# Rebalancing SBUF slots between the general scratch tag and the convolution product tag in a two-layer trunk kernel

A Trainium2 kernel in Tile, reviewed for correctness before it was run.

## The reference

~~~python
import math
import jax, jax.numpy as jnp
from jax import lax
import numpy as np
D_MODEL = 1024
BATCH = 1
SEQ = 512
DEPTH = 2
HEAD_DIM = 64
SC_WIDTH = 512
SC_TAPS = 3
DA_HEADS = 8
DA_WIDTH = DA_HEADS * HEAD_DIM
DA_PAIRS = ((128, 1), (512, 4), (2048, 16))
CC_WIDTH = 512
CC_TAPS = 31
SB_HEADS = 8
SB_WIDTH = SB_HEADS * HEAD_DIM
BLOCK_Q = 128
D_FF = 2816
FFN_TAPS = 3
REL_BUCKETS = 32
REL_MAX_DIST = 2048
EPS = 1e-6
N_EVEN = (DEPTH + 1) // 2
N_ODD = DEPTH // 2
EVEN_IN = 3 * SC_WIDTH + 3 * DA_WIDTH
EVEN_MIX = SC_WIDTH + DA_WIDTH
ODD_IN = 2 * CC_WIDTH + 3 * SB_WIDTH
ODD_MIX = CC_WIDTH + SB_WIDTH
kernel_name = "hybrid_shortconv_dilated_conformer_stickbreak"
def rms_norm(x, g):
    xf = x.astype(jnp.float32)
    y = xf * lax.rsqrt(jnp.mean(xf * xf, axis=-1, keepdims=True) + EPS)
    return (y * g.astype(jnp.float32)).astype(x.dtype)
def layer_norm(x, g, b):
    xf = x.astype(jnp.float32)
    mu = jnp.mean(xf, axis=-1, keepdims=True)
    var = jnp.mean(jnp.square(xf - mu), axis=-1, keepdims=True)
    y = (xf - mu) * lax.rsqrt(var + EPS) * g.astype(jnp.float32) + b.astype(jnp.float32)
    return y.astype(x.dtype)
def causal_dwconv(x, w):
    taps, c = w.shape
    return lax.conv_general_dilated(
        x, w[:, None, :].astype(x.dtype), window_strides=(1,),
        padding=((taps - 1, 0),), dimension_numbers=("NWC", "WIO", "NWC"),
        feature_group_count=c)
def t5_bucket(dist):
    max_exact = REL_BUCKETS // 2
    d = jnp.maximum(dist, 1).astype(jnp.float32)
    large = max_exact + (jnp.log(d / max_exact) / math.log(REL_MAX_DIST / max_exact)
                         * (REL_BUCKETS - max_exact)).astype(jnp.int32)
    large = jnp.minimum(large, REL_BUCKETS - 1)
    return jnp.where(dist < max_exact, dist, large)
def dilated_branch(q, k, v, span, dilation, rel_bias):
    b, s, h, dh = q.shape
    L = s // dilation
    n = b * dilation
    def to_sub(t):
        return jnp.swapaxes(t.reshape(b, L, dilation, h, dh), 1, 2).reshape(n, L, h, dh)
    def from_sub(t):
        t = t.reshape((b, dilation, L) + t.shape[3:])
        return jnp.swapaxes(t, 1, 2).reshape((b, s) + t.shape[3:])
    qs, ks, vs = to_sub(q), to_sub(k), to_sub(v)
    bq = math.gcd(BLOCK_Q, L)
    nb = L // bq
    kp = jnp.pad(ks, ((0, 0), (span, 0), (0, 0), (0, 0)))
    vp = jnp.pad(vs, ((0, 0), (span, 0), (0, 0), (0, 0)))
    idx = jnp.arange(nb)[:, None] * bq + jnp.arange(bq + span)[None, :]
    kb = kp[:, idx]
    vb = vp[:, idx]
    qb = qs.reshape(n, nb, bq, h, dh)
    logits = jnp.einsum("nbqhd,nbkhd->nbhqk", qb, kb) / math.sqrt(dh)
    rel = jnp.arange(bq)[:, None] - jnp.arange(bq + span)[None, :] + span
    valid = ((rel >= 0) & (rel <= span))[None] & ((idx - span) >= 0)[:, None, :]
    bias = rel_bias.astype(jnp.float32)[t5_bucket(jnp.clip(rel, 0, span) * dilation)]
    logits = logits + jnp.transpose(bias, (2, 0, 1))[None, None]
    logits = jnp.where(valid[None, :, None], logits, -jnp.inf)
    m = jnp.max(logits, axis=-1)
    p = jnp.exp(logits - m[..., None])
    den = jnp.sum(p, axis=-1)
    u = jnp.einsum("nbhqk,nbkhd->nbqhd", p, vb)
    m = jnp.transpose(m, (0, 1, 3, 2))
    den = jnp.transpose(den, (0, 1, 3, 2))
    return from_sub(u), from_sub(m), from_sub(den)
def stick_breaking(q, k, v):
    b, s, h, dh = q.shape
    nb = s // BLOCK_Q
    qb = jnp.moveaxis(q.reshape(b, nb, BLOCK_Q, h, dh), 1, 0)
    kpos = jnp.arange(s)
    def one_block(args):
        qi, start = args
        z = jnp.einsum("bqhd,bkhd->bhqk", qi, k) / math.sqrt(dh)
        qpos = start + jnp.arange(BLOCK_Q)
        before = (kpos[None, :] < qpos[:, None])[None, None]
        log_beta = jax.nn.log_sigmoid(z)
        log_rest = jnp.where(before, log_beta - z, 0.0)
        later = lax.cumsum(log_rest, axis=3, reverse=True) - log_rest
        a = jnp.where(before, jnp.exp(log_beta + later), 0.0)
        return jnp.einsum("bhqk,bkhd->bqhd", a, v)
    o = lax.map(one_block, (qb, jnp.arange(nb) * BLOCK_Q))
    return jnp.moveaxis(o, 0, 1).reshape(b, s, h, dh)
def even_mixer(h, w_in, w_out, w_sc, rel_bias):
    b, s, _ = h.shape
    p = h @ w_in
    o1 = SC_WIDTH
    o3 = 3 * SC_WIDTH
    gate_b, gate_c, xa, q, k, v = jnp.split(
        p, [o1, 2 * o1, o3, o3 + DA_WIDTH, o3 + 2 * DA_WIDTH], axis=-1)
    y_a = gate_b * causal_dwconv(gate_c * xa, w_sc)
    heads = lambda t: t.reshape(b, s, DA_HEADS, HEAD_DIM).astype(jnp.float32)
    q, k, v = heads(q), heads(k), heads(v)
    outs = [dilated_branch(q, k, v, win // dil, dil, rel_bias) for win, dil in DA_PAIRS]
    u = jnp.stack([o[0] for o in outs])
    m = jnp.stack([o[1] for o in outs])
    den = jnp.stack([o[2] for o in outs])
    wgt = jnp.exp(m - jnp.max(m, axis=0, keepdims=True))
    o = jnp.einsum("gbsh,gbshd->bshd", wgt, u) / jnp.sum(wgt * den, axis=0)[..., None]
    y_b = o.reshape(b, s, DA_WIDTH).astype(h.dtype)
    return jnp.concatenate([y_a, y_b], axis=-1) @ w_out
def odd_mixer(h, w_in, w_out, w_cc, b_cc, ln_g, ln_b):
    b, s, _ = h.shape
    p = h @ w_in
    c2 = 2 * CC_WIDTH
    a, gate, q, k, v = jnp.split(
        p, [CC_WIDTH, c2, c2 + SB_WIDTH, c2 + 2 * SB_WIDTH], axis=-1)
    g = a * jax.nn.sigmoid(gate)
    g = causal_dwconv(g, w_cc) + b_cc.astype(g.dtype)
    y_c = jax.nn.silu(layer_norm(g, ln_g, ln_b))
    heads = lambda t: t.reshape(b, s, SB_HEADS, HEAD_DIM).astype(jnp.float32)
    y_d = stick_breaking(heads(q), heads(k), heads(v)).reshape(b, s, SB_WIDTH).astype(h.dtype)
    return jnp.concatenate([y_c.astype(h.dtype), y_d], axis=-1) @ w_out
def conv_ffn(h, w_up, w_conv, b_conv, w_down):
    g, u = jnp.split(h @ w_up, 2, axis=-1)
    g = causal_dwconv(g, w_conv) + b_conv.astype(g.dtype)
    return (jax.nn.silu(g) * u) @ w_down
def setup_inputs(seed: int = 0) -> dict:
    key = jax.random.key(seed)
    ks = jax.random.split(key, 20)
    nrm = lambda k, shape, scale: jax.random.normal(k, shape, jnp.float32) * scale
    return {
        "x": nrm(ks[0], (BATCH, SEQ, D_MODEL), 1.0),
        "norm_g": 1.0 + nrm(ks[1], (DEPTH, 4, D_MODEL), 0.05),
        "rel_bias": nrm(ks[2], (REL_BUCKETS, DA_HEADS), 0.5),
        "w_in_even": nrm(ks[3], (N_EVEN, D_MODEL, EVEN_IN), D_MODEL ** -0.5),
        "w_out_even": nrm(ks[4], (N_EVEN, EVEN_MIX, D_MODEL), EVEN_MIX ** -0.5),
        "w_sc": nrm(ks[5], (N_EVEN, SC_TAPS, SC_WIDTH), SC_TAPS ** -0.5),
        "w_in_odd": nrm(ks[6], (N_ODD, D_MODEL, ODD_IN), D_MODEL ** -0.5),
        "w_out_odd": nrm(ks[7], (N_ODD, ODD_MIX, D_MODEL), ODD_MIX ** -0.5),
        "w_cc": nrm(ks[8], (N_ODD, CC_TAPS, CC_WIDTH), CC_TAPS ** -0.5),
        "b_cc": nrm(ks[9], (N_ODD, CC_WIDTH), 0.02),
        "ln_cc_g": 1.0 + nrm(ks[10], (N_ODD, CC_WIDTH), 0.05),
        "ln_cc_b": nrm(ks[11], (N_ODD, CC_WIDTH), 0.02),
        "w_up": nrm(ks[12], (DEPTH, D_MODEL, 2 * D_FF), D_MODEL ** -0.5),
        "w_ffn_conv": nrm(ks[13], (DEPTH, FFN_TAPS, D_FF), FFN_TAPS ** -0.5),
        "b_ffn_conv": nrm(ks[14], (DEPTH, D_FF), 0.02),
        "w_down": nrm(ks[15], (DEPTH, D_FF, D_MODEL), D_FF ** -0.5),
    }
def reference(x, norm_g, rel_bias, w_in_even, w_out_even, w_sc, w_in_odd, w_out_odd,
              w_cc, b_cc, ln_cc_g, ln_cc_b, w_up, w_ffn_conv, b_ffn_conv, w_down):
    for layer in range(DEPTH):
        h = rms_norm(x, norm_g[layer, 0])
        if layer % 2 == 0:
            i = layer // 2
            mix = even_mixer(h, w_in_even[i], w_out_even[i], w_sc[i], rel_bias)
        else:
            i = layer // 2
            mix = odd_mixer(h, w_in_odd[i], w_out_odd[i], w_cc[i], b_cc[i], ln_cc_g[i], ln_cc_b[i])
        x = x + rms_norm(mix, norm_g[layer, 1])
        h = rms_norm(x, norm_g[layer, 2])
        x = x + rms_norm(conv_ffn(h, w_up[layer], w_ffn_conv[layer], b_ffn_conv[layer], w_down[layer]),
                         norm_g[layer, 3])
    return x
_drawn_inputs = setup_inputs
def setup_inputs(seed=0):
    import zlib
    import numpy as np
    out = dict(_drawn_inputs(seed))
    spreads = {}
    factors = {'b_cc': 3.66, 'ln_cc_b': 7.483, 'b_ffn_conv': 3.616}
    for name, (base, spread) in spreads.items():
        noise = np.random.default_rng([zlib.crc32(name.encode()), seed]).standard_normal(out[name].shape)
        drawn = base * np.exp(spread * noise) if base else spread * noise
        out[name] = __import__('jax').numpy.asarray(drawn.astype(out[name].dtype))
    for name, factor in factors.items():
        out[name] = (out[name] * factor).astype(out[name].dtype)
    return out
~~~

## The kernel before

This version deadlocked:

~~~text
DeadlockException: Deadlock detected!
Tile wh1209_6983 (needed by I-6986, InstTensorCopy from kernel.py::118) is waiting for a slot of tag 'wh' of pool 'wpool' (bufs=6); all of that tag's slots are held by wh1081_6358, wh1084_6364, wh1087_6370, wh1192_6859, wh1196_6887, wh1205_6949.
Tile wr1222_7008 (needed by I-7011, InstDMACopy from kernel.py::127) is waiting for a slot of tag 'wr' of pool 'wpool' (bufs=4); all of that tag's slots are held by wr1208_6982, wr1211_6988, wr1216_6996, wr1219_7002.
Tile qsum1108_6441 (needed by I-6442, InstTensorTensor from kernel.py::711) is waiting for a slot of tag 't2' of pool 'tmp' (bufs=6); all of that tag's slots are held by b1098_6412, lsq1104_6430, lsq1105_6433, lsq1106_6436, lsq1107_6439, yt1050_6239.
If the tiles on a line above must be live at the same time, raise bufs= for their tag or give some of them another tag.
  line 875, in kernel: with _tile.TileContext(nc, schedule_with_timeline_sim=True) as tc:
~~~

~~~python
import math
from contextlib import ExitStack
import concourse.bass as bass
import concourse.tile as tile
from concourse import mybir
from concourse.masks import make_identity
from concourse._compat import with_exitstack
F32 = mybir.dt.float32
F32R = mybir.dt.float32r
BF16 = mybir.dt.bfloat16
AF = mybir.ActivationFunctionType
ALU = mybir.AluOpType
PSUM = bass.MemoryType.PSUM
DRAM = bass.MemoryType.DRAM
P = 128
S = 512
NT = S // P
D = 1024
KD = D // P
DFF = 2816
NF = DFF // P
ROUNDS = ((0, 8), (8, 7), (15, 7))
NH = 8
HD = 64
EPS = 1e-6
NEG = -1e30
TW = 640
NB_T4 = 25
NB_T2 = 6
NB_RBC = 2
NB_WR = 4
NB_WH = 6
NWARM = 10
NG = 2
NPART = 3
LN_AT = (("a", 4, 0), ("a", 4, 2), ("a", 4, 3), ("a", 5, 2), ("a", 6, 0))
C_AT = 1
Q_EVEN = (2, 1.5, 1.5, 1.5, 1.5, 1.5, 1.5, 1.4)
Q_ODD = (3.5, 3, 1, 1, 1, 1, 1, 1)
PRE_FILL = 6
POOL_CONV = (1, 3)
NB_CP = 3
W_PRE = (0.8, 0.45)
W_UNIT = (1.5, 1.6)
MANUAL = {mybir.EngineType.PE}
VO_NG = 0
VO_SC = VO_NG + 64
VO_CC = VO_SC + 12
VO_BCC = VO_CC + 124
VO_LNG = VO_BCC + 4
VO_LNB = VO_LNG + 4
VO_FC = VO_LNB + 4
VO_FB = VO_FC + 132
VW = VO_FB + 44
@with_exitstack
def trunk_kernel(ctx, tc, xT, vecs, relb, onehot, lnc, maskb,
                 w1e, wve, woe, w1o, wvo, woo, wup, wd0, wd1, wd2, outT):
    nc = tc.nc
    wdn = (wd0, wd1, wd2)
    cpool = ctx.enter_context(tc.tile_pool(name="cpool", bufs=1))
    wpool = ctx.enter_context(tc.tile_pool(name="wpool", bufs=1))
    big = ctx.enter_context(tc.tile_pool(name="big", bufs=1))
    tmp = ctx.enter_context(tc.tile_pool(name="tmp", bufs=1))
    sml = ctx.enter_context(tc.tile_pool(name="sml", bufs=4))
    psd = ctx.enter_context(tc.tile_pool(name="psd", bufs=1, space=PSUM))
    dram = ctx.enter_context(tc.tile_pool(name="dram", bufs=1, space=DRAM))
    cnt = [0]
    last_v = [None]
    last_a = [None]
    def nm(s):
        cnt[0] += 1
        return f"{s}{cnt[0]}"
    def T4(shape=(P, 2, S), dt=F32R, n="t4"):
        return big.tile(list(shape), dt, tag="t4", name=nm(n), bufs=NB_T4)
    def T2(n="t2", shape=(P, S), dt=F32):
        return tmp.tile(list(shape), dt, tag="t2", name=nm(n), bufs=NB_T2)
    def PB(n="ps"):
        return psd.tile([P, S], F32, tag="ps", name=nm(n), bufs=8)
    def SM(n, w=NT):
        return sml.tile([P, w], F32, tag=n, name=nm(n))
    def vc(i):
        return vec[:, i:i + 1]
    HV = ((0, 0, S // 2), (1, S // 2, S))
    warm = cpool.tile([P, S], BF16, name="warm")
    nc.gpsimd.memset(warm, 0.0)
    wps = PB("warm")
    for _ in range(NWARM):
        nc.tensor.matmul(wps, warm[:, 0:P], warm, start=True, stop=True)
    vec = cpool.tile([P, VW], F32, name="vec")
    nc.scalar.dma_start(vec, vecs)
    x_t = [cpool.tile([P, S], F32, name=f"x{k}") for k in range(KD)]
    def load_x(ks):
        for k in ks:
            nc.sync.dma_start(x_t[k], xT[k])
    ident = cpool.tile([P, P], F32, name="ident")
    make_identity(nc, ident)
    identb = cpool.tile([P, P], BF16, name="identb")
    nc.vector.tensor_copy(identb, ident)
    onesd = cpool.tile([P, 1], F32, name="onesd")
    nc.vector.memset(onesd, 1.0 / D)
    onesc = cpool.tile([P, 1], F32, name="onesc")
    nc.vector.memset(onesc, 1.0 / 512)
    mhalf = cpool.tile([P, NT], F32, name="mhalf")
    nc.vector.memset(mhalf, -0.5)
    rb_sb = cpool.tile([32, NH], F32, name="rb_sb")
    nc.gpsimd.dma_start(rb_sb, relb)
    oh_sb = T4((32, TW), F32, "oh")
    nc.gpsimd.dma_start(oh_sb, onehot)
    lc_sb = T4((1, TW), F32, "lc")
    nc.gpsimd.dma_start(lc_sb, lnc)
    one8 = cpool.tile([1, NH], F32, name="one8")
    nc.vector.memset(one8, 1.0)
    mk_sb = cpool.tile([P, P], BF16, name="mk_sb")
    mk_f = T2("mkf", (P, P))
    nc.gpsimd.dma_start(mk_f, maskb)
    nc.vector.tensor_copy(mk_sb, mk_f)
    def wsplit(raw, wh, wl, sl):
        last_a[0] = nc.scalar.copy(wh[:, sl], raw[:, sl]).ins
        last_v[0] = nc.vector.tensor_tensor(wl[:, sl], raw[:, sl], wh[:, sl].bitcast(F32), op=ALU.subtract).ins
    def walloc(n):
        raw = wpool.tile([P, n], F32, tag="wr", name=nm("wr"), bufs=NB_WR)
        wh = wpool.tile([P, n], F32R, tag="wh", name=nm("wh"), bufs=NB_WH)
        wl = wpool.tile([P, n], F32R, tag="wl", name=nm("wl"), bufs=NB_WH)
        return raw, wh, wl
    def wchunk(src, n):
        raw, wh, wl = walloc(n)
        nc.sync.dma_start(raw, src)
        wsplit(raw, wh, wl, slice(0, n))
        return wh, wl
    def kview(w):
        return w.rearrange("p (k c) -> p k c", c=P)
    def wtile(src, nk):
        wh, wl = wchunk(src, nk * P)
        return kview(wh), kview(wl)
    def mm3(ps, ah, al, bh, bl, first, last):
        nc.tensor.matmul(ps, ah, bh, start=first, stop=False)
        nc.tensor.matmul(ps, ah, bl, start=False, stop=False)
        nc.tensor.matmul(ps, al, bh, start=False, stop=last)
    def kstep(ps, w, k, r, first, last, c0=0, c1=S):
        mm3(ps[:, c0:c1], w[0][:, k], w[1][:, k], r[:, 0, c0:c1], r[:, 1, c0:c1], first, last)
    def mm_tile(ps, w, rhs, nk, c0=0, c1=S):
        for k in range(nk):
            kstep(ps, w, k, rhs[k], k == 0, k == nk - 1, c0, c1)
    def split(dst_h, dst_l, src):
        last_a[0] = nc.scalar.copy(dst_h, src).ins
        last_v[0] = nc.vector.tensor_tensor(dst_l, src, dst_h.bitcast(F32), op=ALU.subtract).ins
    def col_sum(accs, ones, t0=0, t1=NT):
        ps = PB("st")
        for t in range(t0, t1):
            for i, a in enumerate(accs):
                nc.tensor.matmul(ps[:, t:t + 1], a[:, t * P:(t + 1) * P], ones,
                                 start=(i == 0), stop=(i == len(accs) - 1))
        return ps
    def rsq(col, ps, t0=0, t1=NT):
        c0 = SM("c0")
        nc.vector.tensor_scalar(c0[:, t0:t1], ps[:, t0:t1], EPS, None, ALU.add)
        nc.gpsimd.tensor_tensor(col[:, t0:t1], c0[:, t0:t1], mhalf[:, t0:t1], ALU.pow)
    def bcast(col, t0=0, t1=NT):
        ps = PB("bc")
        for t in range(t0, t1):
            nc.tensor.matmul(ps[:, t * P:(t + 1) * P], col[:, t:t + 1].broadcast_to([P, P]), ident,
                             start=True, stop=True)
        return ps
    def ng(l, i, k):
        return vc(VO_NG + (l * 4 + i) * KD + k)
    def RBC():
        return tmp.tile([P, S], F32, tag="rbc", name=nm("rbc"), bufs=NB_RBC)
    class Norm:
        def __init__(self):
            self.us = [T4(n="u") for _ in range(KD)]
            self.col = SM("col")
            self.bc = RBC()
    def make_u(nr, l, i, k, c0, c1):
        g, u, x = ng(l, i, k), nr.us[k], x_t[k]
        nc.scalar.activation(u[:, 0, c0:c1], x[:, c0:c1], AF.Copy, scale=g)
        nc.vector.scalar_tensor_tensor(u[:, 1, c0:c1], x[:, c0:c1], g, u[:, 0, c0:c1].bitcast(F32),
                                       op0=ALU.mult, op1=ALU.subtract)
    def sqadd(acc, y, k, c0, c1):
        if k == 0:
            nc.scalar.activation(acc[:, c0:c1], y[:, c0:c1], AF.Square)
            return None
        sq = T2("sq")
        nc.scalar.activation(sq[:, c0:c1], y[:, c0:c1], AF.Square)
        nc.vector.tensor_tensor(acc[:, c0:c1], acc[:, c0:c1], sq[:, c0:c1], op=ALU.add)
    def first_stats(nr):
        acc = T2("acc")
        for k in range(KD):
            if k == 0:
                nc.gpsimd.tensor_tensor(acc, x_t[k], x_t[k], op=ALU.mult)
            else:
                sq = T2("sq")
                nc.gpsimd.tensor_tensor(sq, x_t[k], x_t[k], op=ALU.mult)
                nc.gpsimd.tensor_tensor(acc, acc, sq, op=ALU.add)
        r = Stage(nr.col, [acc], onesd, None, nr.bc)
        nr.late = (r.sums, r.cast)
    def first_group(srcs):
        nr = Norm()
        ws = [walloc(KD * P) for _ in srcs]
        hs = (slice(0, KD * P // 2), slice(KD * P // 2, KD * P))
        order = [("x", 0), ("w", 0), ("w", 1), ("x", 1), ("w", 2), ("w", 3), ("x", 2), ("x", 3)]
        for what, i in order:
            if what == "x":
                load_x([i])
                make_u(nr, 0, 0, i, 0, S)
            else:
                nc.sync.dma_start(ws[i][0][:, hs[0]], srcs[i][:, hs[0]])
                wsplit(*ws[i], hs[0])
        for i in range(4):
            nc.sync.dma_start(ws[i][0][:, hs[1]], srcs[i][:, hs[1]])
            load_x([4 + i])
            wsplit(*ws[i], hs[1])
            make_u(nr, 0, 0, 4 + i, 0, S)
        pss = [PB("sg") for _ in srcs]
        group(pss, [(kview(w[1]), kview(w[2])) for w in ws], nr, None)
        first_stats(nr)
        return nr, pss
    def half_x(l, i_post, ys, bc, hv, nr, nxt):
        _, c0, c1 = HV[hv]
        for k in range(KD):
            y, x = ys[k], x_t[k]
            nc.vector.scalar_tensor_tensor(y[:, c0:c1], y[:, c0:c1], ng(l, i_post, k), bc[:, c0:c1],
                                           op0=ALU.mult, op1=ALU.mult)
            nc.gpsimd.tensor_tensor(x[:, c0:c1], x[:, c0:c1], y[:, c0:c1], op=ALU.add)
            if nxt:
                make_u(nr, nxt[0], nxt[1], k, c0, c1)
            else:
                nc.sync.dma_start(outT[k][:, c0:c1], x[:, c0:c1])
    class Stage:
        def __init__(self, col, accs, ones, hv, bc=None):
            self.col, self.accs, self.ones, self.bc = col, accs, ones, bc
            self.t = (0, NT) if hv is None else (HV[hv][1] // P, HV[hv][2] // P)
        def sums(self):
            rsq(self.col, col_sum(self.accs, self.ones, *self.t), *self.t)
        def cast(self):
            pb = bcast(self.col, *self.t)
            if self.bc is not None:
                sl = slice(self.t[0] * P, self.t[1] * P)
                nc.scalar.copy(self.bc[:, sl], pb[:, sl])
            return pb
    def xsq(acc, hv):
        for k in range(KD):
            sqadd(acc, x_t[k], k, *HV[hv][1:])
    def transition(l, i_post, ys, post_half, nxt, srcs):
        ws = [wtile(s, KD) for s in srcs]
        col = SM("pcol")
        nr, acc = Norm(), T2("acc")
        pss = [PB("sg") for _ in srcs]
        box = {}
        a0 = post_half(0, None)
        s0 = Stage(col, a0, onesd, 0)
        a1 = post_half(1, s0.sums)
        s1 = Stage(col, a1, onesd, 1)
        bc0 = s0.cast()
        half_x(l, i_post, ys, bc0, 0, nr, nxt)
        r0, r1 = Stage(nr.col, [acc], onesd, 0, nr.bc), Stage(nr.col, [acc], onesd, 1, nr.bc)
        def second():
            half_x(l, i_post, ys, s1.cast(), 1, nr, nxt)
            xsq(acc, 0)
        group(pss, ws, nr, 0, {1: s1.sums, 4: second})
        group(pss, ws, nr, 1, {4: r0.sums, 7: r0.cast})
        xsq(acc, 1)
        nr.late = (r1.sums, r1.cast)
        return nr, pss
    def finish(l, i_post, ys, post_half):
        col = SM("pcol")
        s0 = Stage(col, post_half(0, None), onesd, 0)
        s1 = Stage(col, post_half(1, s0.sums), onesd, 1)
        half_x(l, i_post, ys, s0.cast(), 0, None, None)
        s1.sums()
        half_x(l, i_post, ys, s1.cast(), 1, None, None)
    def group(pss, ws, nr, hv, hooks={}):
        c0, c1 = (0, S) if hv is None else HV[hv][1:]
        for k in range(KD):
            if k in hooks:
                hooks[k]()
            for ps, w in zip(pss, ws):
                kstep(ps, w, k, nr.us[k], k == 0, k == KD - 1, c0, c1)
    def ytiles():
        ts = [T4((P, 2, S), F32, "y") for _ in range(KD // 2)]
        return [ts[k // 2][:, k % 2] for k in range(KD)]
    def last_proj(wsrc, rhs, nk, evac, ys):
        acc = T2("acc")
        for m in range(KD - NG):
            w = wtile(wsrc[m], nk)
            ps = PB("pp")
            mm_tile(ps, w, rhs, nk)
            evac(m, ps, 0, S)
            sqadd(acc, ys[m], m, 0, S)
        ws = [wtile(wsrc[m], nk) for m in range(KD - NG, KD)]
        pss = [PB("pp") for _ in range(NG)]
        def half(hv, hook):
            _, c0, c1 = HV[hv]
            for i in range(NG):
                mm_tile(pss[i], ws[i], rhs, nk, c0, c1)
                if i == 0 and hook:
                    hook()
                m = KD - NG + i
                evac(m, pss[i], c0, c1)
                if i < NG - 1:
                    sqadd(acc, ys[m], m, c0, c1)
                else:
                    sq = T2("sq")
                    nc.scalar.activation(sq[:, c0:c1], ys[m][:, c0:c1], AF.Square)
                    last = sq
            return [acc, last]
        return half
    def ffn_tile(l, j, pg, pu, bc):
        cw = [vc(VO_FC + (l * NF + j) * 3 + q) for q in range(3)]
        gs = T2("gs")
        nc.vector.tensor_tensor(gs, pg, bc, op=ALU.mult)
        c = T2("c")
        nc.scalar.activation(c, gs, AF.Identity, bias=vc(VO_FB + l * NF + j), scale=cw[2])
        nc.vector.scalar_tensor_tensor(c[:, 1:S], gs[:, 0:S - 1], cw[1], c[:, 1:S],
                                       op0=ALU.mult, op1=ALU.add)
        nc.vector.scalar_tensor_tensor(c[:, 2:S], gs[:, 0:S - 2], cw[0], c[:, 2:S],
                                       op0=ALU.mult, op1=ALU.add)
        nc.scalar.activation(c, c, AF.Silu)
        nc.gpsimd.tensor_tensor(c, c, bc, op=ALU.mult)
        f = T2("f")
        nc.vector.tensor_tensor(f, pu, c, op=ALU.mult)
        a = T4(n="act")
        split(a[:, 0], a[:, 1], f)
        return a
    def ffn(l, nr, pre, ys):
        def up(j, hooks=(None, None)):
            pg, pu = PB("pg"), PB("pu")
            mm_tile(pg, wtile(wup[l, j], KD), nr.us, KD)
            if hooks[0]:
                hooks[0]()
            mm_tile(pu, wtile(wup[l, NF + j], KD), nr.us, KD)
            if hooks[1]:
                hooks[1]()
            return pg, pu
        for r, (j0, nj) in enumerate(ROUNDS):
            acts = []
            for j in range(j0, j0 + nj):
                if j < 2:
                    if j == 0:
                        third = up(2, nr.late)
                    pg, pu = pre[2 * j], pre[2 * j + 1]
                elif j == 2:
                    pg, pu = third
                else:
                    pg, pu = up(j)
                acts.append(ffn_tile(l, j, pg, pu, nr.bc))
            if r < 2:
                for m in range(KD):
                    ps = PB("pp")
                    mm_tile(ps, wtile(wdn[r][l, m], nj), acts, nj)
                    if r == 0:
                        nc.scalar.copy(ys[m], ps)
                    else:
                        nc.vector.tensor_tensor(ys[m], ys[m], ps, op=ALU.add)
        def evac(m, ps, c0, c1):
            nc.vector.tensor_tensor(ys[m][:, c0:c1], ys[m][:, c0:c1], ps[:, c0:c1], op=ALU.add)
        return last_proj(wdn[2][l], acts, ROUNDS[2][1], evac, ys)
    def copy_evac(ys):
        def evac(m, ps, c0, c1):
            nc.scalar.copy(ys[m][:, c0:c1], ps[:, c0:c1])
        return evac
    def proj_steps(src, us, out):
        w = wtile(src, KD)
        ps = PB("pj")
        for k in range(KD):
            kstep(ps, w, k, us[k], k == 0, k == KD - 1)
            yield
        out(ps)
    def v_steps(src, us, col, vs):
        pss = [PB("pv") for _ in range(NT)]
        for q in range(4):
            wh, wl = wchunk(src[q], 1024)
            wh = wh.rearrange("p (k c) -> p k c", c=512)
            wl = wl.rearrange("p (k c) -> p k c", c=512)
            for kk in range(2):
                k = 2 * q + kk
                for t in range(NT):
                    sl = slice(t * P, (t + 1) * P)
                    mm3(pss[t], us[k][:, 0, sl], us[k][:, 1, sl], wh[:, kk], wl[:, kk],
                        k == 0, k == KD - 1)
                    yield
        for t in range(NT):
            v = T4((P, NH, 2, HD), F32R, "v")
            pv = pss[t].rearrange("p (h d) -> p h d", d=HD)
            nc.scalar.activation(v[:, :, 0], pv, AF.Copy, scale=col[:, t:t + 1])
            nc.vector.scalar_tensor_tensor(v[:, :, 1], pv, col[:, t:t + 1], v[:, :, 0].bitcast(F32),
                                           op0=ALU.mult, op1=ALU.subtract)
            vs.append(v.rearrange("p h a d -> p h (a d)"))
    def run_all(g):
        for _ in g:
            pass
    class Filler:
        def __init__(self):
            self.q, self.cur = [], None
        def add(self, g):
            self.q.append(g)
        def take(self, n):
            while n > 0:
                if self.cur is None:
                    if not self.q:
                        return
                    self.cur = self.q.pop(0)
                try:
                    next(self.cur)
                    n -= 1
                except StopIteration:
                    self.cur = None
        def drain(self):
            self.take(1 << 30)
    def qk_evac(ps, bc, scale, dst):
        o = T4(n="qk")
        if bc is None:
            split(o[:, 0], o[:, 1], ps)
        else:
            t = T2("qk")
            if scale is None:
                nc.vector.tensor_tensor(t, ps, bc, op=ALU.mult)
            else:
                nc.vector.scalar_tensor_tensor(t, ps, scale, bc, op0=ALU.mult, op1=ALU.mult)
            split(o[:, 0], o[:, 1], t)
        dst.append(o)
    def PT():
        a, b, c = T4(n="pt"), T4(n="pt"), T4((P, 2, 2, S // 2), n="pt")
        return (a, b), c
    def pt_split(pts, ps, i):
        isl = slice(i * P, (i + 1) * P)
        m = min(i + 1, 2)
        v = ps[:, 0:m * P].rearrange("p (j t) -> p j t", t=P)
        split(pts[0][0][:, 0:m, isl], pts[0][1][:, 0:m, isl], v)
        if i >= 2:
            m = i - 1
            v = ps[:, 2 * P:(i + 1) * P].rearrange("p (j t) -> p j t", t=P)
            csl = slice((i - 2) * P, (i - 1) * P)
            split(pts[1][:, 0, 0:m, csl], pts[1][:, 1, 0:m, csl], v)
    def pt_rhs(pts, j, a):
        if j < 2:
            return pts[0][a][:, j, j * P:S]
        return pts[1][:, a, j - 2, (j - 2) * P:S // 2]
    def attention(steps_a, vs, filler, quota, qks, mix, lag=2, hooks={}):
        pend = []
        state = {}
        def do_b():
            h, i, L = pend.pop(0)
            n = (i + 1) * P
            if i == 0:
                state[h] = PT()
            ps = PB("tp")
            for j in range(i + 1):
                nc.tensor.transpose(out=ps[:, j * P:(j + 1) * P], in_=L[:, j * P:(j + 1) * P], identity=ident)
            pt_split(state[h], ps, i)
        def do_c(h):
            pts = state.pop(h)
            pr, par = divmod(h, 2)
            po = PB("po")
            for j in range(NT):
                for a in range(2):
                    nc.tensor.matmul(po[:, j * P:S], vs[j][:, h], pt_rhs(pts, j, a),
                                     start=(j == 0 and a == 0), stop=(j == NT - 1 and a == 1))
            if par == 0:
                state["y", pr] = T2("yt")
            yt = state["y", pr]
            lo = T2("pvlo")
            nc.scalar.copy(lo[0:HD], po[HD:P])
            nc.vector.tensor_tensor(yt[par * HD:(par + 1) * HD], po[0:HD], lo[0:HD], op=ALU.add)
            if par == 1:
                y = T4(n="yb")
                split(y[:, 0], y[:, 1], yt)
                mix[4 + pr] = y
        seq = []
        units = [(h, i) for h in range(NH) for i in range(NT)]
        for n, (h, i) in enumerate(units):
            seq.append(("a", h, i))
            if n >= lag:
                ph, pi = units[n - lag]
                seq.append(("b", ph, pi))
                if pi == C_AT and ph > 0:
                    seq.append(("c", ph - 1, 0))
        for ph, pi in units[-lag:]:
            seq.append(("b", ph, pi))
        seq.append(("c", NH - 1, 0))
        for op, h, i in seq:
            if (op, h, i) in hooks:
                hooks[op, h, i]()
            if op == "a":
                if h % 2 == 0 and i == 0 and h > 0:
                    while len(qks[h // 2]) < 2:
                        filler.take(1)
                pend.append((h, i, steps_a(h, i, *qks[h // 2])))
            elif op == "b":
                do_b()
            else:
                if h == 0:
                    while len(vs) < NT:
                        filler.take(1)
                do_c(h)
            state["f"] = state.get("f", 0.0) + quota(h, op)
            n = int(state["f"])
            state["f"] -= n
            filler.take(n)
    def mixer_even(nr, pre):
        us, col, bc = nr.us, nr.col, nr.bc
        mix = [None] * KD
        vs = []
        qks = [[] for _ in range(NH // 2)]
        def qk(pr):
            yield from proj_steps(w1e[12 + pr], us, lambda ps: qk_evac(ps, bc, 0.125, qks[pr]))
            yield from proj_steps(w1e[16 + pr], us, lambda ps: qk_evac(ps, bc, None, qks[pr]))
        g = qk(1)
        for hook in nr.late:
            for _ in range(KD // 2):
                next(g)
            hook()
        run_all(g)
        fl = Filler()
        fl.add(v_steps(wve, us, col, vs))
        qk_evac(pre[0], bc, 0.125, qks[0])
        qk_evac(pre[1], bc, None, qks[0])
        zb = dram.tile([NH, P, TW], F32, name="zb")
        zr = dram.tile([NH, TW], F32, name="zr")
        fr = T4((NH, TW), F32, "fr")
        for c0, cn in ((0, 512), (512, TW - 512)):
            ps = PB("fb")
            nc.tensor.matmul(ps[0:NH, 0:cn], rb_sb, oh_sb[:, c0:c0 + cn], start=True, stop=False)
            nc.tensor.matmul(ps[0:NH, 0:cn], one8, lc_sb[:, c0:c0 + cn], start=False, stop=True)
            nc.scalar.copy(fr[:, c0:c0 + cn], ps[0:NH, 0:cn])
        nc.gpsimd.dma_start(zr, fr)
        zs = []
        def load_z(h):
            nc.gpsimd.dma_start(zb[h], zr[h:h + 1].broadcast_to([P, TW]))
            if h % 2 == 0:
                load_z.t = T4((P, 2, S), F32, "zt")
            src = zb[h].rearrange("p w -> (p w)")[P - 1:P - 1 + P * (TW - 1)]
            src = src.rearrange("(p w) -> p w", w=TW - 1)[:, 0:S]
            nc.gpsimd.dma_start(load_z.t[:, h % 2], src)
            zs.append(load_z.t[:, h % 2])
        for h in range(4):
            load_z(h)
        fl.drain()
        def sc(j, given=None):
            st = {}
            def put(name):
                def f(ps):
                    if name == "gb":
                        c = st["c"]
                        nc.gpsimd.tensor_tensor(c, c, bc, op=ALU.mult)
                        ff = T2("scf")
                        nc.vector.tensor_tensor(ff, ps, c, op=ALU.mult)
                        y = T4(n="ya")
                        split(y[:, 0], y[:, 1], ff)
                        mix[j] = y
                        return
                    t = T2(name)
                    nc.vector.tensor_tensor(t, ps, bc, op=ALU.mult)
                    st[name] = t
                    if name == "xa":
                        gc = st["gc"]
                        nc.gpsimd.tensor_tensor(t, t, gc, op=ALU.mult)
                        cw = [vc(VO_SC + j * 3 + q) for q in range(3)]
                        c = T2("scc")
                        nc.scalar.activation(c, t, AF.Copy, scale=cw[2])
                        nc.vector.scalar_tensor_tensor(c[:, 1:S], t[:, 0:S - 1], cw[1], c[:, 1:S],
                                                       op0=ALU.mult, op1=ALU.add)
                        nc.vector.scalar_tensor_tensor(c[:, 2:S], t[:, 0:S - 2], cw[0], c[:, 2:S],
                                                       op0=ALU.mult, op1=ALU.add)
                        st["c"] = c
                return f
            if given:
                put("gc")(given[0])
                put("xa")(given[1])
            else:
                yield from proj_steps(w1e[4 + j], us, put("gc"))
                yield from proj_steps(w1e[8 + j], us, put("xa"))
            yield from proj_steps(w1e[j], us, put("gb"))
        fl.add(sc(0, pre[2:4]))
        for g in (qk(2), sc(1), qk(3), sc(2), sc(3)):
            fl.add(g)
        def step_a(h, i, q, k):
            if i == 0:
                if h >= 2 and h + 2 < NH:
                    load_z(h + 2)
                step_a.mx, step_a.nmx, step_a.den, step_a.rden = SM("mx"), SM("nmx"), SM("den"), SM("rden")
            mx, nmx, den, rden = step_a.mx, step_a.nmx, step_a.den, step_a.rden
            rs = slice((h % 2) * HD, (h % 2 + 1) * HD)
            n = (i + 1) * P
            isl = slice(i * P, n)
            ps = PB("s")
            mm3(ps[:, 0:n], q[rs, 0, isl], q[rs, 1, isl], k[rs, 0, 0:n], k[rs, 1, 0:n], True, True)
            L = T2("L")
            nc.vector.tensor_tensor_reduce(
                out=L[:, 0:n], in0=ps[:, 0:n], in1=zs[h][:, S - n:S], scale=1.0, scalar=-3e38,
                op0=ALU.add, op1=ALU.max, accum_out=mx[:, i:i + 1])
            nc.vector.tensor_scalar(nmx[:, i:i + 1], mx[:, i:i + 1], -1.0, None, ALU.mult)
            nc.scalar.activation(L[:, 0:n], L[:, 0:n], AF.Exp, bias=nmx[:, i:i + 1],
                                 accum_out=den[:, i:i + 1])
            nc.vector.reciprocal(rden[:, i:i + 1], den[:, i:i + 1])
            nc.vector.tensor_scalar(L[:, 0:n], L[:, 0:n], rden[:, i:i + 1], None, ALU.mult)
            return L
        attention(step_a, vs, fl, lambda h, op: Q_EVEN[h], qks, mix)
        fl.drain()
        return mix
    def mixer_odd(nr, pre):
        us, col, bc = nr.us, nr.col, nr.bc
        mix = [None] * KD
        vs = []
        qks = [[] for _ in range(NH // 2)]
        def ga(j, hooks=(None, None), step=None):
            pg, pa = PB("pg"), PB("pa")
            for ps, m, hook in ((pg, 4 + j, hooks[0]), (pa, j, hooks[1])):
                w = wtile(w1o[m], KD)
                for k in range(KD):
                    kstep(ps, w, k, us[k], k == 0, k == KD - 1)
                    if step:
                        step()
                if hook:
                    hook()
            return pg, pa
        ga2 = ga(2, nr.late)
        ones = tmp.tile([P, S], F32, tag="rbc", name="ones", bufs=NB_RBC)
        nc.gpsimd.memset(ones, 1.0)
        scol, ncol = SM("scol"), SM("ncol")
        nc.vector.tensor_scalar(scol, col, 0.125, None, ALU.mult)
        nc.vector.tensor_scalar(ncol, col, -0.125, None, ALU.mult)
        gps = [T4((P, 2, S), F32, "gp") for _ in range(2)]
        ats = [T4((P, 2, S), F32, "ca") for _ in range(2)]
        gp = [gps[j // 2][:, j % 2] for j in range(4)]
        accs = [ats[j // 2][:, j % 2] for j in range(4)]
        def glu(j, pg, pa):
            sg = T2("sg")
            nc.vector.tensor_tensor(sg, pg, bc, op=ALU.mult)
            nc.scalar.activation(sg, sg, AF.Sigmoid)
            g, acc = gp[j], accs[j]
            nc.vector.tensor_tensor(g, pa, bc, op=ALU.mult)
            nc.gpsimd.tensor_tensor(g, g, sg, op=ALU.mult)
            def cw(q):
                return vc(VO_CC + j * 31 + q)
            if j in POOL_CONV:
                aops.extend(conv_act(acc, g, cw, j))
            else:
                acc = PB("cv")
                ops.extend(conv(acc, g, cw, j))
                ops.append(lambda: nc.vector.tensor_copy(accs[j], acc))
        def conv(acc, g, cw, j):
            def tap0():
                return nc.vector.tensor_scalar(acc, g, cw(30), vc(VO_BCC + j), ALU.mult, ALU.add)
            def tap(d):
                return lambda: nc.vector.scalar_tensor_tensor(acc[:, d:S], g[:, 0:S - d], cw(30 - d),
                                                              acc[:, d:S], op0=ALU.mult, op1=ALU.add)
            return [tap0] + [tap(d) for d in range(1, 31)]
        def conv_act(acc, g, cw, j):
            def tap0():
                nc.scalar.activation(acc, g, AF.Identity, bias=vc(VO_BCC + j), scale=cw(30))
            def tap(d):
                def f():
                    pr = tmp.tile([P, S], F32, tag="cp", name=nm("cp"), bufs=NB_CP)
                    nc.scalar.activation(pr[:, 0:S - d], g[:, 0:S - d], AF.Copy, scale=cw(30 - d))
                    nc.gpsimd.tensor_tensor(acc[:, d:S], acc[:, d:S], pr[:, 0:S - d], op=ALU.add)
                return f
            return [tap0] + [tap(d) for d in range(1, 31)]
        ops, aops = [], []
        due = [0.0, 0.0]
        def weave(n):
            for i, (q, after) in enumerate(((ops, last_v), (aops, last_a))):
                due[i] += n[i]
                while due[i] >= 1 and q:
                    due[i] -= 1
                    with tc.issue_after(after[0]):
                        q.pop(0)()
        glu(0, pre[0], pre[1])
        glu(1, pre[2], pre[3])
        glu(2, *ga2)
        glu(3, *ga(3, step=lambda: weave(W_PRE)))
        def qk(pr):
            yield from proj_steps(w1o[8 + pr], us, lambda ps: qk_evac(ps, None, None, qks[pr]))
            yield from proj_steps(w1o[12 + pr], us, lambda ps: qk_evac(ps, bc, None, qks[pr]))
        for _ in qk(0):
            weave(W_PRE)
        fl = Filler()
        fl.add(v_steps(wvo, us, col, vs))
        for pr in range(1, NH // 2):
            fl.add(qk(pr))
        def step_a(h, i, q, k):
            rs = slice((h % 2) * HD, (h % 2 + 1) * HD)
            n = (i + 1) * P
            isl = slice(i * P, n)
            ps = PB("z")
            mm3(ps[:, 0:n], q[rs, 0, isl], q[rs, 1, isl], k[rs, 0, 0:n], k[rs, 1, 0:n], True, False)
            nc.tensor.matmul(ps[:, isl], identb, mk_sb, start=False, stop=True)
            b, g = T2("b"), ps
            nc.scalar.activation(b[:, 0:n], ps[:, 0:n], AF.Sigmoid, scale=scol[:, i:i + 1])
            last_a[0] = nc.scalar.activation(g[:, 0:n], ps[:, 0:n], AF.Sigmoid, scale=ncol[:, i:i + 1]).ins
            r = g[:, 0:n][:, ::-1]
            nc.vector.tensor_tensor_scan(r, r, ones[:, 0:n], 1.0, ALU.mult, ALU.mult)
            last_v[0] = nc.vector.tensor_tensor(b[:, 0:n - 1], b[:, 0:n - 1], g[:, 1:n], op=ALU.mult).ins
            weave(W_UNIT)
            return b
        def quota(h, op):
            return Q_ODD[h]
        pss, wts = [], []
        def parts():
            wts.extend(wtile(woo[m], KD) for m in range(NPART))
            pss.extend(PB("pp") for m in range(NPART))
            for ks in ((4, 5), (0, 1, 2, 3, 6)):
                for m in range(NPART):
                    for k in ks:
                        while mix[k] is None:
                            yield
                        kstep(pss[m], wts[m], k, mix[k], k == 4, False)
                        yield
        fl.add(parts())
        def total(ts, n):
            t = T2(n)
            nc.gpsimd.tensor_tensor(t, ts[0], ts[1], op=ALU.add)
            nc.gpsimd.tensor_tensor(t, t, ts[2], op=ALU.add)
            nc.gpsimd.tensor_tensor(t, t, ts[3], op=ALU.add)
            return t
        st = {}
        def ln0():
            weave((1000, 1000))
            st["a"] = total(accs, "asum")
        def ln1():
            ms = col_sum([st["a"]], onesc)
            st["m"] = SM("mcol")
            nc.vector.tensor_copy(st["m"], ms[:, 0:NT])
        def ln2():
            mbc = bcast(st["m"])
            sqs = []
            for j in range(4):
                nc.vector.tensor_tensor(accs[j], accs[j], mbc, op=ALU.subtract)
                sq = T2("lsq")
                nc.scalar.activation(sq, accs[j], AF.Square)
                sqs.append(sq)
            st["q"] = total(sqs, "qsum")
        def ln3():
            st["r"] = SM("rcol")
            rsq(st["r"], col_sum([st["q"]], onesc))
        def ln4():
            rbc = bcast(st["r"])
            for j in range(4):
                nc.vector.tensor_tensor(accs[j], accs[j], rbc, op=ALU.mult)
                f = T2("lnf")
                nc.scalar.activation(f, accs[j], AF.Silu, bias=vc(VO_LNB + j), scale=vc(VO_LNG + j))
                y = T4(n="yc")
                split(y[:, 0], y[:, 1], f)
                mix[j] = y
        fl.take(PRE_FILL)
        attention(step_a, vs, fl, quota, qks, mix, hooks=dict(zip(LN_AT, (ln0, ln1, ln2, ln3, ln4))))
        fl.drain()
        return mix, pss, wts
    def out_odd(mix, pss, wts, ys):
        acc = T2("acc")
        def done(m, ps):
            nc.scalar.copy(ys[m], ps)
            sqadd(acc, ys[m], m, 0, S)
        for m in (NPART, NPART + 1):
            wts.append(wtile(woo[m], KD))
            pss.append(PB("pp"))
            for k in range(KD - 1):
                kstep(pss[m], wts[m], k, mix[k], k == 0, False)
        for m in range(NPART + 2):
            kstep(pss[m], wts[m], KD - 1, mix[KD - 1], False, True)
            done(m, pss[m])
        for m in range(NPART + 2, KD - NG):
            ps = PB("pp")
            mm_tile(ps, wtile(woo[m], KD), mix, KD)
            done(m, ps)
        ws = [wtile(woo[m], KD) for m in range(KD - NG, KD)]
        pl = [PB("pp") for _ in range(NG)]
        def half(hv, hook):
            _, c0, c1 = HV[hv]
            for i in range(NG):
                m = KD - NG + i
                mm_tile(pl[i], ws[i], mix, KD, c0, c1)
                if i == 0 and hook:
                    hook()
                nc.scalar.copy(ys[m][:, c0:c1], pl[i][:, c0:c1])
                if i < NG - 1:
                    sqadd(acc, ys[m], m, c0, c1)
                else:
                    last = T2("sq")
                    nc.scalar.activation(last[:, c0:c1], ys[m][:, c0:c1], AF.Square)
            return [acc, last]
        return half
    def ffn_srcs(l):
        return [wup[l, 0], wup[l, NF], wup[l, 1], wup[l, NF + 1]]
    ctx.enter_context(tc.manual_schedule(engines=MANUAL))
    with tc.manual_schedule(engines={mybir.EngineType.Activation, mybir.EngineType.DVE}):
        nr, pre = first_group([w1e[m] for m in (12, 16, 4, 8)])
    for l in range(2):
        if l == 0:
            mix = mixer_even(nr, pre)
            ys = ytiles()
            half = last_proj(woe, mix, KD, copy_evac(ys), ys)
        else:
            res = mixer_odd(nr, pre)
            ys = ytiles()
            half = out_odd(*res, ys)
        nr, pre = transition(l, 1, ys, half, (l, 2), ffn_srcs(l))
        ys = ytiles()
        half = ffn(l, nr, pre, ys)
        if l == 0:
            nr, pre = transition(l, 3, ys, half, (1, 0), [w1o[4], w1o[0], w1o[5], w1o[1]])
        else:
            finish(l, 3, ys, half)
def _consts():
    import numpy as np
    w = np.arange(TW)
    d = 511 - w
    dd = np.maximum(d, 1).astype(np.float32)
    big = 16 + (np.log(dd / np.float32(16)) / np.float32(math.log(2048 / 16)) * np.float32(16)).astype(np.int32)
    b = np.where(d < 16, d, np.minimum(big, 31))
    onehot = np.zeros((32, TW), np.float32)
    lnc = np.full((1, TW), NEG, np.float32)
    for i in range(TW):
        if d[i] >= 0:
            onehot[b[i], i] = 1.0
            c = int(d[i] <= 128) + int(d[i] % 4 == 0) + int(d[i] % 16 == 0)
            if c:
                lnc[0, i] = math.log(c)
    r = np.arange(P)
    mask = np.where(r[:, None] <= r[None, :], NEG, 0.0).astype(np.float32)
    return onehot, lnc, mask
def _layout(inputs):
    import numpy as np
    def f(n):
        return np.asarray(inputs[n])
    def mblk(w, k=P):
        kk, m = w.shape[0] // P, w.shape[1] // P
        return w.reshape(kk, P, m, P).transpose(2, 1, 0, 3).reshape(m, P, kk * P)
    def vblk(w):
        return w.reshape(4, 2, P, 512).transpose(0, 2, 1, 3).reshape(4, P, 1024)
    def chan(v):
        return v.reshape(v.shape[0], -1, P).transpose(2, 1, 0)
    a = {}
    a["xT"] = f("x")[0].T.reshape(KD, P, S)
    parts = [f("norm_g").reshape(8 * KD, P).T]
    parts.append(chan(f("w_sc")[0]).reshape(P, -1))
    parts.append(chan(f("w_cc")[0]).reshape(P, -1))
    for n in ("b_cc", "ln_cc_g", "ln_cc_b"):
        parts.append(f(n).reshape(4, P).T)
    parts.append(np.concatenate([chan(f("w_ffn_conv")[l]).reshape(P, -1) for l in range(2)], 1))
    parts.append(f("b_ffn_conv").reshape(2 * NF, P).T)
    a["vecs"] = np.concatenate(parts, 1)
    a["relb"] = f("rel_bias")
    a["onehot"], a["lnc"], a["maskb"] = _consts()
    we = f("w_in_even")[0]
    a["w1e"] = mblk(we[:, :2560])
    a["wve"] = vblk(we[:, 2560:])
    a["woe"] = mblk(f("w_out_even")[0])
    wo = f("w_in_odd")[0]
    a["w1o"] = mblk(wo[:, :2048])
    a["wvo"] = vblk(wo[:, 2048:])
    a["woo"] = mblk(f("w_out_odd")[0])
    wu = f("w_up")
    a["wup"] = np.stack([mblk(wu[l]) for l in range(2)])
    wd = f("w_down")
    for r, (j0, nj) in enumerate(ROUNDS):
        a[f"wd{r}"] = np.stack([mblk(wd[l][j0 * P:(j0 + nj) * P]) for l in range(2)])
    return {n: np.ascontiguousarray(v) for n, v in a.items()}
_ORDER = ["xT", "vecs", "relb", "onehot", "lnc", "maskb", "w1e", "wve", "woe", "w1o", "wvo",
          "woo", "wup", "wd0", "wd1", "wd2"]
def kernel(**inputs):
    import numpy as _np
    import concourse.bacc as _bacc
    import concourse.tile as _tile
    from concourse import mybir as _mybir
    from concourse.bass_utils import run_bass_kernel_spmd as _run
    lay = _layout(inputs)
    nc = _bacc.Bacc("TRN2", target_bir_lowering=False, num_devices=1)
    arrays, args = {}, []
    for name in _ORDER:
        arr = lay[name]
        arrays[f"in_{name}_dram"] = arr
        args.append(nc.dram_tensor(f"in_{name}_dram", arr.shape, _mybir.dt.from_np(arr.dtype),
                                   kind="ExternalInput").ap())
    args.append(nc.dram_tensor("outT_dram", (KD, P, S), F32, kind="ExternalOutput").ap())
    with _tile.TileContext(nc, schedule_with_timeline_sim=True) as tc:
        trunk_kernel(tc, *args)
    r = _run(nc, [arrays], core_ids=[0])
    got = r.results[0]["outT_dram"].reshape(D, S).T
    return _np.ascontiguousarray(got)[None]
~~~

## The change

The kernel runs both trunk layers feature-major, with the PE stream in written order and the other engines scheduled by Tile. The odd layer's convolution and layer-norm steps are woven into the stick-breaking attention. This version gives the shared `t2` scratch tag a seventh slot, so that the layer-norm squares and their sum can be live beside the attention temporaries. It takes the 2 KiB from the `cp` ring that holds the ScalarE tap products, so SBUF use stays the same.

~~~diff
--- before.py
+++ after.py
@@ -25,9 +25,9 @@
 EPS = 1e-6
 NEG = -1e30
 TW = 640
 NB_T4 = 25
-NB_T2 = 6
+NB_T2 = 7
 NB_RBC = 2
 NB_WR = 4
 NB_WH = 6
 NWARM = 10
@@ -38,9 +38,9 @@
 Q_EVEN = (2, 1.5, 1.5, 1.5, 1.5, 1.5, 1.5, 1.4)
 Q_ODD = (3.5, 3, 1, 1, 1, 1, 1, 1)
 PRE_FILL = 6
 POOL_CONV = (1, 3)
-NB_CP = 3
+NB_CP = 2
 W_PRE = (0.8, 0.45)
 W_UNIT = (1.5, 1.6)
 MANUAL = {mybir.EngineType.PE}
 VO_NG = 0
~~~

## The check

The check is the build for the chip, then a run in the instruction-level simulator with its race detector on. The run must end, and the outputs must be finite and agree with the reference within bounds. The ways it can end:

A. it passes
B. a data race: two accesses to the same memory (SBUF, PSUM or DRAM) that nothing orders, a PSUM bank conflict among them
C. a semaphore race: a wait that different increments can meet, or an increment or clear that is not ordered with a wait and can change what the wait sees
D. deadlock or hang: instructions wait on each other for ever, whether the build finds the cycle, the simulator stops, or the run times out
E. NaN or inf turns up in an output or on the way
F. wrong values: finite, but they differ from the reference by more than the check allows
G. a read of memory that was never written or still holds another tile's data, or an access out of bounds
H. the build refuses the kernel: no space, an operand or instruction that the hardware rules do not allow, or a check of the builder such as low-precision accumulation
I. the chip stops the program with an error

## The review, before the run

**Space.** Every `t2` and `cp` slot is 512 fp32, or 2048 B per partition.
- `tmp` was 6+2+3 slots and is now 7+2+2, which is 22528 B both times.
- The other pools are `cpool` about 20160, `wpool` 65536, `big` 25×4096 = 102400, and `sml` 11 tags × 4 × 32 = 1408.
- The total is about 212032 B. The Trainium skill's SBUF page gives about 208 KiB (212992 B) usable, so it fits with under 1 KiB spare.

**The reported cycle.** Tile numbers place it at `ln2`, the hook before `("a",4,3)`.
- `b1098` is the result of unit (4,2). `yt1050` is pair 1's output, opened by `do_c(2)`. The four `lsq` tiles take the rest, and `qsum` needs a seventh slot.
- `yt` is freed only after `lo = T2("pvlo")` in `do_c(3)`, and that tile comes after `qsum` in tag order.
- `b1098` is freed by its transposes at b(4,2). The PE runs in written order. Right after c(3) the filler resumes `parts()` with `kstep(pss[0], wts[0], 5, mix[5], ...)`, which needs the `yb` made from `yt`.
- So neither holder can leave before `qsum` gets a slot. The `wh` and `wr` lines are weight prefetch stuck behind the stalled PE.

**With seven slots.**
- `yt`, b(4,2), four `lsq` and `qsum` make exactly 7.
- b(4,1) is not an eighth. Its transposes follow a(4,3), need only PSUM, and come before the `mix[5]` step. The old dump shows it already gone.
- The three GpSimd adds in `total` wait on nothing from the PE, and they free all four `lsq`. That leaves 3 held and 4 free.
- b(4,3) and `pvlo` then get slots, `yt` is split into `yb`, and the PE continues. This is the place that deserves the least trust, because the margin is zero.

**Later `t2` peaks.**
- n=20: `qsum`, b(4,2), b(4,3), b(5,0), so 4. `ln3` frees `qsum`.
- `ln4`: `yt`, b(5,2) and b(5,3) are held while the PE may wait on `mix[0]`. Each `lnf` is released by ACT/DVE in `split`, so it progresses.
- After c(5): `yt`, b(6,2), b(6,3) and `pvlo`, so 4.
- `out_odd` and `transition`: two `acc`, two `last` and a passing `sq`, so 5.

**`cp` at 2.** ACT writes `pr` and GpSimd adds it into `acc`. No PE step lies between, and `issue_after` orders only the ACT instruction behind an older one. Two slots cost overlap but close no cycle. At `ln0`, `weave((1000, 1000))` just streams the rest through.

**Other tags.**
- `t4` near c(3): q/k 4, v 4, `ats` 2, `gps` at most 2, PT 6, mix 2, so 20 of 25. At `ln4` it is also about 20. After attention, mix 8 + ys 4 + u 8 = 20.
- `wh`: three held by `parts`, then m=3, 4, 5 make 6. The first three leave at `k = KD - 1`, before m=6 is needed. Later 2 + 4 = 6, as in layer 0.
- PSUM: 3 `parts` banks plus z, tp, po and bc stay under 8. In `out_odd` it is 5, then 6, then two `pl` as earlier ones are evacuated.
- `rbc`: `bc` and `ones`, 2 of 2. The next norm's `bc` is written after attention.

**Values.**
- Every `parts` group starts at k==4 and ends at k=7 in `out_odd`; m=3 and 4 start at k==0.
- Strict causal mask: `r <= c` gets -1e30, so b=0 and g=1. The reversed scan with `g[:, 1:n]` gives the later product.
- PT blocks that are never written are never read: `pt_rhs` starts at `j*P`.
- DVE operations take at most one PSUM input: `acc` in the convolution, `g` in the product.
- Layer-norm mean, variance and affine match the reference.

**Races.** Tile derives all waits, the only added edges are ordering ones, and slot reuse is tracked. Neither constant changes an operand or an address pattern.

Chances: A 0.84, B 0.01, C 0.01, D 0.07, E 0.01, F 0.03, G 0.01, H 0.02, I 0.00.

Forecast: A

## The result

The version passed the check.

## Why

**What the failed run fixes.** With six `t2` slots the waiter is `qsum1108_6441`, and the holders are `yt1050`, `b1098` and `lsq1104` to `lsq1107`. `nm` counts upward in code order, so the order is `yt`, `b`, the four `lsq`, then `qsum`.

The numbers can be placed. `b1098` follows the `z` tile of its unit. Three `pt` tiles and one `tp` of head 4's first transposes take 1099 to 1102. The `bc` of `ln2` takes 1103, the four squares 1104 to 1107, and `qsum` 1108. So `b1098` belongs to unit (4,2), and `yt1050` was opened by `do_c(2)`.

**Why six slots closed a cycle.** Each holder needed something that lay behind `qsum`.
- The squares are released by the adds in `total`, and the first add writes `qsum`.
- `yt` is released after `lo = T2("pvlo")` in `do_c(3)`, and that tile comes later in the tag than `qsum`.
- `b1098` is released by its transposes. The PE runs in written order, and after c(3) the quota of 1 takes one filler step. `parts()` was waiting at `while mix[k] is None` for k=5, so this step is the `kstep` that reads `mix[5]`, which is split from that same `yt`.

**Why seven slots open it.** The dump shows what was left when nothing more could run with six slots. `b` of (4,1) is no longer among the holders, so it does not compete. The seventh slot goes to the next first write of the tag, `qsum`. The three GpSimd adds then release all four squares. The `b` tile of (4,3) and `pvlo` get slots, `yb` is written, and the PE moves on.

**The other two lines were consequences.**
- Counted through `parts` and `out_odd`, `wh1081`, `wh1084` and `wh1087` are the three `parts` weights. `wh1192`, `wh1196` and `wh1205` are m=3, 4 and 5, and `wh1209` is m=6.
- The first three leave only at `kstep(pss[m], wts[m], KD - 1, mix[KD - 1], False, True)`, behind the stalled PE.
- `wr1208` and `wr1211` hold raw weights whose split lacks `wh` slots. `wr1216` and `wr1219` are the next transition's, and `wr1222` waits behind them.
- `NB_WH` and `NB_WR` were not touched, and the version passed.

**Why `cp` could give up a slot.** ScalarE writes `pr`, and GpSimd reads it in `nc.gpsimd.tensor_tensor(acc[:, d:S], acc[:, d:S], pr[:, 0:S - d], op=ALU.add)`. No PE step lies between the two, and Tile orders the reuse. `weave((1000, 1000))` in `ln0` empties the queue before the layer norm reads `accs`.

**Space.** `tmp` stays at 11 slots of 2048 B. The review's total is 212032 B, against about 208 KiB (212992 B) in the Trainium skill's SBUF page.

**Small slips (not run).**
- Raising `NB_T2` without lowering `NB_CP` would come to about 214080 B, over that figure.
- Hooking `ln2` one operation later, at `("b", 4, 1)`, would put the `b` tile of (4,3) ahead of `qsum`. By the same count seven holders would wait on an eighth tile.

**Not settled.** Both constants changed in one run, so no run shows `NB_CP = 2` with six slots or `NB_CP = 3` with seven. The pass shows that seven suffice, not how much room is left at other places, nor what a shallower `cp` ring costs in time.

## On a chip

The pass covers the build, the ordering and the values in the simulator; no chip run is shown. By the Trainium skill's ScalarE page, functions such as `Sigmoid`, `Exp` and `Silu` are table approximations with per-function error budgets, so the error on the chip would have to be measured there. The time cost of two `cp` slots is open as well.

## The review in hindsight

The forecast was right. The deciding step was to place the holders of the old dump in the program and show why neither long-lived one could leave: "Right after c(3) the filler resumes `parts()`" with a step that reads `mix[5]`, made from the very `yt` in question. That explained why `b1098` was stuck although its transposes look unrelated to the layer norm.

The second step was to count the seven tiles and ask whether the `b` of (4,1) would be an eighth. The review closed this with the dump, where that tile is already gone, and with its place in the PE order, before the `mix[5]` step.

It also read the `wh` and `wr` lines as effects and not as separate shortages, which the tile numbers bear out. It summed SBUF before accepting the exchange with `cp`. No real flaw stands out. The 0.07 left on D fits a count that meets the slot number exactly.

## What to carry to other kernels

When a deadlock report lists several tags, put every waiter and holder in code order and look for a waiter whose tag's holders cannot leave before it gets its slot; the other lines may be prefetch stuck behind a stalled in-order engine. Before trusting one more slot, list the tiles that must be live together at that point and check that the next tile of the tag can finish and release others. When the slot is taken from another tag, check that the donor's writer and reader do not wait on the stalled engine, and add up the bytes again.
